# A change to a kernel

A Trainium2 kernel in raw Bass. Each change is traced through the code before it is run; then its result is given, and at the end why.

## The inputs

From the reference program:

~~~python
D_MODEL = 2048
BATCH = 1
SEQ = 128
DEPTH = 4
DEC_BATCH = 1
DEC_SEQ = 256
PAST_LEN = 128
GRID_W = 64
N_MIXERS = 3
N_A = (DEPTH + 2) // 3
N_B = (DEPTH + 1) // 3
N_C = DEPTH // 3
NORM_EPS = 1e-6
MLA_HEADS = 16
QK_NOPE = 128
QK_ROPE = 64
V_HEAD = 128
KV_LORA = 512
MLA_WIDTH = MLA_HEADS * V_HEAD
MLA_NQ = MLA_HEADS * (QK_NOPE + QK_ROPE)
MLA_IN = MLA_NQ + KV_LORA + QK_ROPE + MLA_WIDTH
ROPE_BASE = 10000.0
Q_BLOCK = 128
S5_WIDTH = D_MODEL
S5_GROUP = 16
S5_GROUPS = S5_WIDTH // S5_GROUP
S5_STATE = 64
DT_MIN = 1e-3
DT_MAX = 1e-1
GLA_HEADS = 4
GLA_DK = D_MODEL // 2 // GLA_HEADS
GLA_DV = D_MODEL // GLA_HEADS
GATE_RANK = 16
GATE_NORM = 16.0
GLA_CHUNK = 64
GLA_NK = GLA_HEADS * GLA_DK
GLA_NV = GLA_HEADS * GLA_DV
GLA_IN = 2 * GLA_NK + 2 * GLA_NV + 2 * GATE_RANK
kernel_name = "hybrid_diffusion_mla_s5_gla_step"
~~~

The reference program's inputs, by name, type and shape:

~~~text
x_prompt: float32 [1, 128, 2048]
x_sample: float32 [1, 256, 2048]
cache_mla_ckv: float32 [1, 2, 128, 512]
cache_mla_krope: float32 [1, 2, 128, 64]
state_s5: float32 [1, 1, 2, 128, 64, 2]
state_gla: float32 [1, 1, 2, 4, 256, 512]
c: float32 [1, 2048]
c_ctx: float32 [2048]
ada_w: float32 [4, 2048, 6144]
ada_b: float32 [4, 6144]
norm_pre: float32 [4, 2048]
norm_post: float32 [4, 2048]
mla_w_in: float32 [2, 2048, 5696]
mla_kv_norm: float32 [2, 512]
mla_w_ukv: float32 [2, 512, 4096]
mla_w_out: float32 [2, 2048, 2048]
s5_w_in: float32 [1, 2048, 4096]
s5_a_re: float32 [1, 2, 128, 64]
s5_a_im: float32 [1, 2, 128, 64]
s5_log_dt: float32 [1, 2, 128]
s5_b_re: float32 [1, 2, 128, 64, 16]
s5_b_im: float32 [1, 2, 128, 64, 16]
s5_c_re: float32 [1, 2, 128, 16, 64]
s5_c_im: float32 [1, 2, 128, 16, 64]
s5_d: float32 [1, 2048]
s5_w_glu: float32 [1, 2048, 2048]
s5_b_glu: float32 [1, 2048]
s5_w_out: float32 [1, 2048, 2048]
gla_w_in: float32 [1, 2048, 6176]
gla_w_g2: float32 [1, 2, 16, 1024]
gla_b_g: float32 [1, 2, 1024]
gla_norm: float32 [1, 512]
gla_w_out: float32 [1, 2048, 2048]
~~~

## The kernel

This version passes the check below. Parts that the changes do not touch are left out, as marked.

~~~python
from contextlib import ExitStack
import numpy as np
import concourse.bass as bass
from concourse import mybir
ALU = mybir.AluOpType
ACT = mybir.ActivationFunctionType
AX = mybir.AxisListType
F32 = mybir.dt.float32
U32 = mybir.dt.uint32
F32R = mybir.dt.float32r
P = 128
D = 2048
KT = D // P
CTX, LAT, PAST = 128, 256, 128
TOK = CTX + LAT
NT = TOK // P
COND = ((0, 0, CTX), (1, CTX, TOK))
TILE_COND = (0, 1, 1)
DEPTH = 4
EPS = 1e-6
GC = 512
HEADS, NOPE, ROPE, VH, LORA = 16, 128, 64, 128, 512
NQ = HEADS * (NOPE + ROPE)
KEYS = CTX + LAT + PAST
SM_SCALE = float(NOPE + ROPE) ** -0.5
ROPE_BASE, GRID_W = 10000.0, 64
SG, SC, SN, ST = 128, 16, 64, 8
SCH = TOK // ST
SCX = CTX // ST
GH, GDK, GDV, GRANK, GCH = 4, 256, 512, 16, 64
# ... lines 31 to 42 left out
    half = ROPE // 2
# ... lines 44 to 52 left out
        first = d % half < half // 2
# ... lines 54 to 81 left out
    at, n = {}, ADA_START
# ... lines 83 to 90 left out
def ring_order(layers):
    after_ = ada_after(layers)
    ring = [("ada", a, s) for a in range(ADA_START) for s in range(4)]
    for name, groups, _ in layer_jobs(layers):
        for g in range(groups):
            for s in range(4):
                ring.append((name, g, s))
                if (name, g) in after_:
                    ring.append(("ada", after_[name, g], s))
# ... lines 100 to 111 stand in the diff
    with ctx:
        def sb(name, shape, dt=F32):
            return ctx.enter_context(nc.sbuf_tensor(name, shape, dt))
        def sem(name):
            return ctx.enter_context(nc.semaphore(name))
        raw = sb("raw", [P, 4, 4, GC])
        with nc.sbuf_tensor("w_hi", [P, 2, 4, GC], F32R) as w_hi, nc.sbuf_tensor("w_lo", [P, 2, 4, GC], F32R) as w_lo:
            pass
        mrow = sb("mrow", [P, 8 * 2 * GC])
        ident = sb("ident", [P, P])
        vecs = sb("vecs", [P, 4, P])
        mod = sb("mod", [P, DEPTH, 48, 2])
        silu_pad = sb("silu_pad", [P, 2 * KT + 30])
        silu_c = silu_pad[:, 0:2 * KT].rearrange("p (k c) -> p k c", c=2)
        small = sb("small", [P, 64])
        arena = sb("arena", [P, ARENA])
        with nc.sbuf_tensor("hT_lo", [P, KT, TOK], F32R) as hT_lo, nc.sbuf_tensor("hT_hi", [P, KT, TOK], F32R) as hT_hi:
            pass
        scratch = sb("scratch", [P, 2 * KT * TOK])
        h32 = scratch[:, 0:KT * TOK].rearrange("p (a b) -> p a b", a=KT)
# ... lines 132 to 138 left out
        def nth(l):
            return sum(1 for m in layers if m < l and m % 3 == l % 3)
        def view(at, *shape):
            n = int(np.prod(shape))
            assert at + n <= ARENA, (at, shape)
            v = arena[:, at:at + n]
            if len(shape) == 2:
                return v.rearrange("p (a b) -> p a b", a=shape[0])
            if len(shape) == 3:
                return v.rearrange("p (a b c) -> p a b c", a=shape[0], b=shape[1])
            if len(shape) == 5:
                return v.rearrange("p (a b c d e) -> p a b c d e", a=shape[0], b=shape[1], c=shape[2], d=shape[3])
            if len(shape) == 4:
                return v.rearrange("p (a b c d) -> p a b c d", a=shape[0], b=shape[1], c=shape[2])
            return v
        banks = [ctx.enter_context(nc.psum_tensor(f"bank{i}", [P, 512], F32)) for i in range(8)]
# ... lines 155 to 162 left out
        h_ready = sem("h_ready")
        h_hi_ready = sem("h_hi_ready")
        sums_ready = sem("sums_ready")
        bank_taken = [sem(f"bank_taken{m}") for m in range(4)]
        stage_done = sem("stage_done")
# ... lines 168 to 173 left out
        stage_names = stage_list(layers)
        def after(name):
            return 3 * (stage_names.index(name) + 1)
# ... lines 177 to 179 left out
            def at(self, name):
                assert stage_names[self.n] == name, (stage_names[self.n], name)
                self.eng.drain().then_inc(stage_done, 1)
                self.n += 1
                self.eng.wait_ge(stage_done, 3 * self.n)
        def chunk(name, g, s):
            return DENSE[name, g, s]
        def taken_before(name, g, m):
            return sum(banks_used(k[0]) > m for k in groups_[:groups_.index((name, g))])
# ... lines 189 to 216 left out
        def load_job(sp, name, groups, weight, col0, cols=GC):
            load_parts(sp, name, weight, col0, cols, 0, 4 * groups)
        def load_parts(sp, name, weight, col0, cols, first, end):
            wv = weight.rearrange("(s k p) n -> s p k n", k=4, p=P)
# ... lines 221 to 229 stand in the diff
                        pe.wait_ge(bank_taken[m], taken_before(name, g, m))
                    if s == 0 and bank_wait:
                        bank_wait(m)
                    for k in range(4):
                        kt = 4 * s + k
                        first, last = kt == 0, kt == KT - 1
                        if tiles is not None:
                            width = tiles[m]
                            at = sum(tiles[:m])
                            for n, (wp, hp) in enumerate(((w_hi, hT_hi), (w_hi, hT_lo), (w_lo, hT_hi))):
                                mm = nc.tensor.matmul(banks[m][0:width, 0:TOK], wp[:, slot, k, at:at + width],
                                                      hp[:, kt, :], start=(first and n == 0), stop=(last and n == 2))
                        else:
                            for n, (hp, wp) in enumerate(((hT_hi, w_hi), (hT_hi, w_lo), (hT_lo, w_hi))):
                                mm = nc.tensor.matmul(banks[m][:, 0:cols], hp[:, kt, m * P:(m + 1) * P],
                                                      wp[:, slot, k, 0:cols],
                                                      start=(first and n == 0), stop=(last and n == 2))
                    if s == 3:
# ... lines 248 to 253 stand in the diff
                    pe_ada_part(pe, ADA_AFTER[name, g], s)
                if between:
                    between(s)
        def pe_ada_part(pe, a, s):
# ... lines 258 to 260 left out
            for k in range(4):
                at = 2 * (4 * s + k)
                mm = nc.tensor.matmul(banks[4][32 * k:32 * k + 32, :], silu_pad[:, at:at + 32], raw_of("ada", a, s)[:, k, :],
# ... lines 264 to 268 left out
        def pe_ada_turn(pe, a):
            pe.wait_ge(ada_copied, a + 1)
            if a - 1 in ADA_READ:
                pe.wait_ge(ada_turned, a + ada_reads(a))
            for j in range(4):
                at = 8 * (a % ADA_LAYER) + 2 * j
                nc.tensor.matmul(banks[5][:, at:at + 2], ada_rows(a)[:, j * P:(j + 1) * P], ada_pick, start=True, stop=True)
            nc.tensor.drain().then_inc(ada_turned, 1)
# ... lines 277 to 327 left out
        def stream(eng, name, write=None, between=None, ahead=None):
            groups = [j[1] for j in jobs if j[0] == name][0]
            for g in range(groups):
                for s in range(1, 5):
                    if ahead:
                        ahead(g, s)
                    if s < 4:
                        split_chunk(eng, name, g, s)
                    else:
                        split_next(eng, name, g)
                    if s == 1 and eng == "act" and (name, g - 1) in ADA_AFTER:
                        act_ada(ADA_AFTER[name, g - 1])
                    if between:
                        between(g, s)
                if write:
                    write(g)
            if eng == "act" and (name, groups - 1) in ADA_AFTER:
                act_ada(ADA_AFTER[name, groups - 1])
        def bank_ready(eng, name, g, m):
            eng.wait_ge(sums_ready, SUMS[name, g] + m + 1)
# ... lines 348 to 353 stand in the diff
                h_splits[eng] += 1
                if eng == "act":
                    nc.scalar.activation(hT_hi[:, k, :], h32[:, k, :], ACT.Copy)
# ... lines 357 to 363 stand in the diff
               "norm_post": (1, 0), "gla_b_g": (1, 64), "ada0": (2, 0), "ada1": (3, 0)}
        rows_v = view(6656, 4, P)
        def vec(name, at=0, n=16):
# ... lines 367 to 386 left out
        v_sb = scratch[:, 10240:12288].rearrange("p (b t v) -> p b t v", b=2, t=4)
# ... lines 388 to 400 stand in the diff
        sm = small[:, 16:24]
        eps_c = small[:, 63:64]
# ... lines 403 to 416 left out
        G_scale = view(22752, KT, 2)
        INPUT_LOADS = 12
        rows_zero = sem("rows_zero")
        result_out = sem("result_out")
        MLA_LOADS = 7
        def pe_program(pe):
            st = Stages(nc.tensor)
            pe.wait_ge(inputs_in, 16 * INPUT_LOADS)
            for a in range(4):
                mm = nc.tensor.transpose(banks[0][:, a * P:(a + 1) * P], rows_v[:, a, :], ident[:, :])
            mm.then_inc(rows_turned, 1)
            pe.wait_ge(silu_ready, 1)
            for a in range(ADA_START):
                pe_ada(pe, a)
# ... lines 431 to 469 stand in the diff
                    if (g, s) == (4, 0):
                        pe_ada_turn(pe, 11)
                    pe_s5_ahead(pe, 4 * g + s)
                return step if l == 0 else None
# ... lines 474 to 480 stand in the diff
                group_sums(pe, f"gate{l}", g, [P] * 4, between=lambda s, g=g: pe_keys(pe, l, 4 * g + s))
# ... lines 482 to 484 left out
        def pe_keys(pe, l, n):
            base = nth(l)
# ... lines 487 to 557 left out
        heads_done = sem("heads_done")
# ... lines 559 to 576 left out
        def pe_attention(pe, st, l):
# ... lines 578 to 617 left out
            for h in range(HEADS):
# ... lines 619 to 634 left out
                pe.wait_ge(kv_copied, 2 * base + 4 * pair + 4)
                if h:
                    pe.wait_ge(heads_done, n)
                v_ = v_sb[:, pair % 2, :, hh * VH:(hh + 1) * VH]
                nc.tensor.matmul(banks[6][:, 0:CTX], v_[:, 0, :], pT[:, 0, 0:CTX], start=True, stop=True)
                for kk in range(3):
# ... lines 641 to 649 stand in the diff
            act.wait_ge(vecs_ready, 1)
# ... lines 651 to 654 left out
            for a in range(ADA_START):
                act_ada(a)
                act_s5_fills(act, a)
# ... lines 658 to 708 stand in the diff
                    bank_ready(nc.scalar, f"q{l}", g, m)
                    act_copy(qn[:, 2 * g + m, :], banks[m][:, 0:TOK])
# ... lines 711 to 714 left out
            def ahead(g, s):
                if l == 0:
                    act_s5_ahead(act, 4 * g + s - 1)
# ... lines 718 to 753 left out
            for h in range(HEADS):
# ... lines 755 to 758 left out
                act.wait_ge(probsT_ready, base + h + 1)
                act_copy(pT[:, 1:3, :], banks[4][:, :].rearrange("p (a b) -> p a b", a=2))
# ... lines 761 to 769 stand in the diff
            nc.vector.memset(silu_pad[:, 2 * KT:], 0.0)
# ... lines 771 to 779 left out
# ... lines 780 to 836 stand in the diff
                nc.vector.tensor_copy(qr[:, g, :], banks[2][:, 0:TOK])
                bank_free(nc.vector, 2)
# ... lines 839 to 890 left out
            for h in range(HEADS):
# ... lines 892 to 897 left out
                dve.wait_ge(probsT_ready, base + h + 1)
# ... lines 899 to 903 left out
# ... lines 904 to 913 stand in the diff
        g_gate = view(6144, GH, 2, 2, TOK)
        g_res = view(6144, KT, TOK)
# ... lines 916 to 937 left out
        x_back = sem("x_back")
# ... lines 939 to 962 left out
        g_gated = sem("g_gated")
        g_ctx_stored = sem("g_ctx_stored")
        def pe_gla(pe, st, l):
# ... lines 966 to 979 left out
            def after_unit(h):
                def wait(m):
                    if m < NT:
                        pe.wait_ge(g_o_normed, NT * h + m + 1)
                    else:
                        pe.wait_ge(g_sc_act, 2 * h + 2)
                return wait
            def turning(h):
                def between(s):
                    if s < 2:
# ... lines 990 to 996 stand in the diff
                group_sums(pe, f"va{l}", g, None)
            pe_unit(pe, l, 0)
            group_sums(pe, f"r0_{l}", 0, [P] * 4, bank_wait=after_unit(0))
            pe_unit(pe, l, 1)
            group_sums(pe, f"r1_{l}", 0, [P] * 4, bank_wait=after_unit(1), between=turning(0))
# ... lines 1002 to 1006 left out
            group_sums(pe, f"r2_{l}", 0, [P] * 4, bank_wait=after_unit(2))
            pe_unit(pe, l, 3)
            group_sums(pe, f"r3_{l}", 0, [P] * 4, bank_wait=after_unit(3), between=turning(2))
            for q in range(4):
# ... lines 1011 to 1019 stand in the diff
                pe.wait_ge(g_o_normed, NT * (h + 1))
                pe.wait_ge(g_sc_act, 2 * (h + 1))
                pe.wait_ge(g_sc_dve, 2 * (h + 1))
            if q >= 2:
                pe.wait_ge(g_gated, n - 1)
            for t in range(NT):
                mm = nc.tensor.transpose(banks[6 + q % 2][:, t * P:(t + 1) * P], g_o[h % 2][:, t, q * P:(q + 1) * P], ident[:, :])
# ... lines 1027 to 1086 left out
        def act_gla(act, st, l):
            def qk_write(name, which, h):
                def write(g):
                    if h:
                        act.wait_ge(g_o_turned, 4 * (h - 1))
                    for m in range(2):
                        bank_ready(nc.scalar, f"{name}{l}", g, m)
                        act_copy(g_qk[:, 0, which, m, :], banks[m][:, 0:TOK])
                        bank_free(nc.scalar, m)
                return write
            def v_write(name):
                def write(g):
                    for t in range(2):
                        bank_ready(nc.scalar, f"{name}{l}", g, t)
                        act_copy(g_v[:, g, t, :], banks[t][:, :])
                        bank_free(nc.scalar, t)
                return write
            def r_write(h):
                def write(g):
                    for m in range(4):
                        bank_ready(nc.scalar, f"r{h}_{l}", g, m)
                        nc.scalar.activation(g_res[:, 4 * h + m, :], banks[m][:, 0:TOK], ACT.Silu)
                        nc.scalar.drain().then_inc(g_r_ready, 1)
                        nc.scalar.drain().then_inc(bank_taken[m], 1)
# ... lines 1111 to 1131 left out
                def between(g, s):
                    if g == group and s == 2:
                        decays(h, 0)
                    if g == group and s == 3:
                        decays(h, 1)
# ... lines 1137 to 1159 left out
            act_unit(act, 2)
# ... lines 1161 to 1169 stand in the diff
                first, second = slice(d * GCH, (d + 1) * GCH), slice((1 - d) * GCH, (2 - d) * GCH)
# ... lines 1171 to 1174 left out
            act_copy(g_kdT, banks[3][:, :].rearrange("p (d n) -> p d n", d=2)).then_inc(g_kd_copied, 1)
# ... lines 1176 to 1184 left out
        def dve_gla(dve, st, l):
# ... lines 1186 to 1192 left out
                def write(g):
                    if h:
                        dve.wait_ge(g_o_turned, 4 * h)
                    for m in range(2, 4):
                        bank_ready(v, f"{name}{l}", g, m)
                        v.tensor_copy(g_qk[:, 1, which, m - 2, :], banks[m][:, 0:TOK])
                        bank_free(v, m)
                return write
            def v_write(name):
                def write(g):
                    bank_ready(v, f"{name}{l}", g, 2)
                    v.tensor_copy(g_v[:, g, 2, :], banks[2][:, :])
                    bank_free(v, 2)
# ... lines 1206 to 1277 left out
            def gate(h, half):
                for q in (2 * half, 2 * half + 1):
                    dve.wait_ge(g_o_turned, 4 * h + q + 1)
                    dve.wait_ge(g_r_ready, 4 * h + q + 1)
                    v.tensor_tensor(g_res[:, 4 * h + q, :], banks[6 + q % 2][:, 0:TOK], g_res[:, 4 * h + q, :], ALU.mult)\
                        .then_inc(g_gated, 1)
# ... lines 1284 to 1320 left out
            dve_unit(dve, 2)
# ... lines 1322 to 1335 stand in the diff
            for d in range(2):
# ... lines 1337 to 1350 left out
            for t in range(NT):
                dve.wait_ge(g_ssq_ready, NT * h + t + 1)
# ... lines 1353 to 1355 left out
                                       in1=g_gamma, op0=ALU.mult, op1=ALU.mult).then_inc(g_o_normed, 1)
# ... lines 1357 to 1370 stand in the diff
                nc.gpsimd.dma_start(g_w2[d * GRANK:(d + 1) * GRANK, d, :], w["gla_w_g2"][0, d]).then_inc(g_small, 16)
            nc.gpsimd.dma_start(g_mask, consts["gla_mask"]).then_inc(g_small, 16)
            nc.gpsimd.dma_start(g_edge, consts["gla_edge"]).then_inc(g_small, 16)
            nc.gpsimd.dma_start(g_gamma, w["gla_norm"][0:1, :].broadcast_to([P, GDV])).then_inc(g_small, 16)
# ... lines 1375 to 1393 left out
        first_junk = mrow[:, 4096:6144]
# ... lines 1395 to 1686 left out
        def dve_s5_out_weights(dve, hb):
# ... lines 1688 to 1700 left out
            for d in range(2):
# ... lines 1702 to 1704 left out
                last = v.scalar_tensor_tensor(out=im, in0=im, scalar=-1.0, in1=t[:, 0], op0=ALU.mult, op1=ALU.subtract)
# ... lines 1706 to 1789 left out
        SCE = SCH + 2
        s5_u = view(12800, SG, SCE)
        s5_z = view(12800, KT, TOK)
        s5_gate_back = view(6400, KT, TOK)
# ... lines 1794 to 1830 left out
# ... lines 1831 to 1837 stand in the diff
# ... lines 1838 to 1882 left out
# ... lines 1883 to 1889 stand in the diff
# ... lines 1890 to 1900 left out
            for half in range(2):
                for d in range(2):
                    for r in range(2):
                        at = 64 * d + 32 * half
# ... lines 1905 to 1918 stand in the diff
# ... lines 1919 to 1970 left out
        def act_s5(act, st, l):
# ... lines 1972 to 2004 left out
# ... lines 2005 to 2023 stand in the diff
# ... lines 2024 to 2059 left out
        def dve_s5(dve, st, l):
# ... lines 2061 to 2087 left out
            dve.wait_ge(state_turned, 1)
# ... lines 2089 to 2106 stand in the diff
            nc.gpsimd.dma_start(ident[:, :], consts["ident"]).then_inc(inputs_in, 16)
# ... lines 2108 to 2125 left out
            for l in layers:
# ... lines 2127 to 2132 left out
                    pool_mla(pool, l)
# ... lines 2134 to 2146 stand in the diff
            nc.gpsimd.dma_start(gamma, w["mla_kv_norm"][j:j + 1, :].broadcast_to([P, LORA])).then_inc(small_in, 16)
# ... lines 2148 to 2150 left out
            pool.wait_ge(kv_normed, nth(l) + 1)
            nc.gpsimd.dma_start(outs[2][0, j], ckv_sb[:, 0, :]).then_inc(stored, 16)
# ... lines 2153 to 2155 left out
        def sp_program(sp):
# ... lines 2157 to 2159 left out
            for l in layers:
# ... lines 2161 to 2178 left out
                if l % 3 == 2:
                    w_in = w["gla_w_in"][j]
                    load_job(sp, f"glr{l}", 1, w_in, 2 * GH * GDK + 2 * D, 2 * GRANK)
                    for pair, name in enumerate("ab"):
                        load_job(sp, f"q{name}{l}", 1, w_in, pair * GC)
                        load_job(sp, f"k{name}{l}", 1, w_in, GH * GDK + pair * GC)
                        load_job(sp, f"v{name}{l}", 2, w_in, 2 * GH * GDK + 2 * pair * GC)
# ... lines 2186 to 2191 stand in the diff
        block.gpsimd(pool_program)
# ... lines 2193 to 2197 left out
_OUTS = [(1, CTX, D), (1, LAT, D), (1, 2, CTX, LORA), (1, 2, CTX, ROPE), (1, 1, 2, SG, SN, 2), (1, 1, 2, GH, GDK, GDV)]
# ... lines 2199 to 2206 left out
    outs = [nc.dram_tensor(f"out_{i}", shape, F32, kind="ExternalOutput").ap() for i, shape in enumerate(_OUTS)]
# ... lines 2208 to 2211 left out
~~~

## The check

Each version is built for the chip and then run in the instruction-level simulator with its race detector on. The run must end, and the outputs must be finite and agree with the reference within bounds. A version can fail by a data race, a semaphore race, a deadlock, NaN or inf, wrong values, a read of memory that it has not written, or a refusal by the build. The simulator fills memory that was never written with NaN and refuses most reads of bytes that still belong to an earlier tile.

## Change 1, to the kernel above

~~~diff
--- before.py
+++ after.py
@@ -100,12 +100,9 @@
     return ring
 def stage_list(layers):
     names = []
-    kinds = {0: ("attended", "split"),
-             1: ("projected", "gated_y", "glu", "split"), 2: ("attended", "split")}
     for l in layers:
-        names += [f"norm{l}.{s}" for s in ("stats", "scales", "scaled", "turned0", "copied0", "turned1", "copied1", "split")]
-        names += [f"mix{l}.{s}" for s in kinds[l % 3]]
-        names += [f"out{l}.{s}" for s in ("gate_copied", "projected", "stats", "rstd", "added")]
+        if l % 3 == 1:
+            names.append(f"mix{l}.projected")
     return names
 def build(nc, ins, outs, consts, layers=range(DEPTH)):
     ctx = ExitStack()
@@ -221,9 +218,11 @@
             for n in range(first, end):
                 g, s = n // 4, n % 4
                 load_part(sp, name, g, s, wv[s, :, :, col0 + g * cols:col0 + (g + 1) * cols], cols)
-        def group_sums(pe, name, g, tiles, cols=GC, bank_wait=None, between=None, ahead=None):
+        def group_sums(pe, name, g, tiles, cols=GC, bank_wait=None, between=None, ahead=None, inputs=None):
             for s in range(4):
                 pe.wait_ge(lo_ready, chunk(name, g, s) + 1)
+                if inputs:
+                    pe.wait_ge(h_lo_ready, h_quarter(inputs, s))
                 slot = chunk(name, g, s) % 2
                 for m in range(banks_used(name)):
                     if s == 0 and taken_before(name, g, m):
@@ -248,6 +247,9 @@
                         mm.then_inc(sums_ready, 1)
                 if s < 3:
                     mm.then_inc(chunk_used, 1)
+                if s == 0 and bank_wait:
+                    for m in range(4, 8):
+                        bank_wait(m)
                 if ahead:
                     ahead(s)
                 if (name, g) in ADA_AFTER:
@@ -348,6 +350,10 @@
         def bank_free(eng, m):
             eng.drain().then_inc(bank_taken[m], 1)
         h_splits = {"act": 0, "dve": 0}
+        h_lo_ready = sem("h_lo_ready")
+        H_SETS = [f"{kind}{l}" for l in layers for kind in (("norm", "y", "mix") if l % 3 == 1 else ("norm", "mix"))]
+        def h_quarter(name, q):
+            return 4 * H_SETS.index(name) + q + 1
         def split_h(eng, quarters=range(4), h32=h32):
             for q in quarters:
                 k = slice(4 * q, 4 * q + 4)
@@ -357,7 +363,7 @@
                     nc.scalar.drain().then_inc(h_hi_ready, 1)
                 else:
                     nc.vector.wait_ge(h_hi_ready, h_splits[eng])
-                    nc.vector.tensor_tensor(hT_lo[:, k, :], h32[:, k, :], hT_hi[:, k, :], ALU.subtract)
+                    nc.vector.tensor_tensor(hT_lo[:, k, :], h32[:, k, :], hT_hi[:, k, :], ALU.subtract).then_inc(h_lo_ready, 1)
         def act_copy(out, in_):
             return nc.scalar.activation(out, in_, ACT.Copy)
         VEC = {"c_ctx": (0, 0), "c": (0, 16), "b_glu": (0, 32), "d": (0, 48), "norm_pre": (0, 64),
@@ -388,13 +394,25 @@
         o_sb = view(0, NT, D)
         gate_bc = view(6144, 2, D)
         sq_junk = view(10240, D)
-        xn = view(0, NT, D)
         G_small = view(12544, KT, 2)
         p_sb = view(tmp0 + 4096, 2, 3, LAT + PAST)
         pT = view(tmp0 + 6400, 4, LAT)
         ss = small[:, 0:3]
         ss_parts = small[:, 32:44].rearrange("p (t g) -> p t g", t=NT)
+        ss_rest = small[:, 24:27]
+        rs2 = small[:, 52:55]
+        root_diag = view(15360, NT, P)
         gates_ready = sem("gates_ready")
+        gate_spread = sem("gate_spread")
+        gate_taken = sem("gate_taken")
+        out_squared = sem("out_squared")
+        parts_ready = sem("parts_ready")
+        out_root_ready = sem("out_root_ready")
+        x_root_ready = sem("x_root_ready")
+        diag_ready = sem("diag_ready")
+        norm_turned = sem("norm_turned")
+        norm_taken = [sem("norm_taken_act"), sem("norm_taken_dve")]
+        glu_ready = sem("glu_ready")
         x_added = sem("x_added")
         rs = small[:, 3:6]
         mx = small[:, 8:16]
@@ -431,39 +449,48 @@
                 pe_s5_fills(pe, a)
             pe_ada_turn(pe, ADA_START - 1)
             for l in layers:
-                pe_norm(pe, st, l)
+                pe_norm(pe, l)
                 [pe_mla, pe_s5, pe_gla][l % 3](pe, st, l)
-                pe_out(pe, st, l)
-        def pe_norm(pe, st, l):
-            st.at(f"norm{l}.stats")
-            st.at(f"norm{l}.scales")
-            st.at(f"norm{l}.scaled")
-            for half in range(2):
-                for k in range(8 * half, 8 * half + 8):
-                    for t in range(NT):
-                        nc.tensor.transpose(banks[k % 8][:, t * P:(t + 1) * P], xn[:, t, k * P:(k + 1) * P],
-                                            ident[:, :])
-                st.at(f"norm{l}.turned{half}")
-                st.at(f"norm{l}.copied{half}")
-            st.at(f"norm{l}.split")
-        def pe_spread_gate(pe, l):
+                pe_out(pe, l)
+        def turned_tile(k, t):
+            return banks[k % 8][:, 384:512] if k >= 8 and t == 0 else banks[k % 8][:, t * P:(t + 1) * P]
+        def turned_latents(k):
+            return banks[k % 8][:, CTX:TOK]
+        def pe_norm(pe, l):
+            def turn(k, t):
+                return nc.tensor.matmul(turned_tile(k, t), x[:, t, k * P:(k + 1) * P], root_diag[:, t, :],
+                                        start=True, stop=True, skip_group_check=True)
+            for t in range(NT):
+                pe.wait_ge(diag_ready, NT * (parked(l) - 1) + t + 1)
+                for k in range(KT if t == 0 else 8):
+                    mm = turn(k, t)
+                    if t == NT - 1:
+                        mm.then_inc(norm_turned, 1)
+            for k in range(8, KT):
+                pe.wait_ge(norm_taken[k % 2], 8 * (parked(l) - 1) + (k - 8) // 2 + 1)
+                turn(k, 1)
+                turn(k, 2).then_inc(norm_turned, 1)
+        def first_banks(l):
+            def wait(m):
+                nc.tensor.wait_ge(norm_taken[m % 2], 8 * (parked(l) - 1) + 4 + m // 2 + 1)
+            return wait
+        def pe_spread_gate(pe, l, q):
             pe.wait_ge(gates_ready, parked(l))
             for c in range(2):
-                for k in range(KT):
-                    nc.tensor.matmul(banks[c * 4 + k // 4][:, (k % 4) * P:(k % 4 + 1) * P],
-                                     G_small[:, k, c:c + 1].broadcast_to([P, P]), ident[:, :],
-                                     start=True, stop=True)
-        def pe_out(pe, st, l):
-            st.at(f"out{l}.gate_copied")
-            def last_turned(s):
-                if l == 0 and s == 0:
-                    pe_ada_turn(pe, 23)
+                if q:
+                    pe.wait_ge(gate_taken, 8 * (parked(l) - 1) + 2 * q + c - 1)
+                for k in range(4 * q, 4 * q + 4):
+                    mm = nc.tensor.matmul(banks[6 + c][:, (k % 4) * P:(k % 4 + 1) * P],
+                                          G_small[:, k, c:c + 1].broadcast_to([P, P]), ident[:, :], start=True, stop=True)
+                mm.then_inc(gate_spread, 1)
+        def pe_out(pe, l):
             for g in range(4):
-                group_sums(pe, f"out{l}", g, None, between=last_turned if g == 3 else None)
-            st.at(f"out{l}.projected")
-            st.at(f"out{l}.stats")
-            st.at(f"out{l}.rstd")
-            st.at(f"out{l}.added")
+                def between(s, g=g):
+                    if g == 0:
+                        pe_spread_gate(pe, l, s)
+                    if (l, g, s) == (0, 3, 0):
+                        pe_ada_turn(pe, 23)
+                group_sums(pe, f"out{l}", g, None, between=between, inputs=f"mix{l}" if g == 0 else None)
         def pe_mla(pe, st, l):
             def ahead(g):
                 def step(s):
@@ -474,7 +501,8 @@
             def between(g):
                 return (lambda s: pe_s5_between(pe, 4 * g + s)) if l == 0 else None
             for g in range(8):
-                group_sums(pe, f"q{l}", g, [P] * 3, between=between(g), ahead=ahead(g))
+                group_sums(pe, f"q{l}", g, [P] * 3, bank_wait=first_banks(l) if g == 0 else None, between=between(g), ahead=ahead(g),
+                           inputs=f"norm{l}" if g == 0 else None)
             group_sums(pe, f"ckv{l}", 0, None, between=between(8), ahead=ahead(8))
             group_sums(pe, f"krope{l}", 0, [P])
             for g in range(4):
@@ -641,9 +669,6 @@
                     nc.tensor.matmul(banks[6][:, CTX:TOK], v_[:, 1 + kk, :], pT[:, 1 + kk, :],
                                      start=(kk == 0), stop=(kk == 2))
                 nc.tensor.drain().then_inc(heads_ready, 1)
-            st.at(f"mix{l}.attended")
-            pe_spread_gate(pe, l)
-            st.at(f"mix{l}.split")
         def act_program(act):
             st = Stages(nc.scalar)
             act.wait_ge(inputs_in, 16 * INPUT_LOADS)
@@ -658,51 +683,54 @@
                 if a == ADA_START - 2:
                     act.wait_ge(x_in, 32)
                     for t in range(NT):
-                        nc.scalar.activation(first_junk, x[:, t, :], ACT.Square, accum_out=ss[:, t:t + 1])
-                        nc.scalar.drain()
+                        act_root_of_x(act, t, first_junk)
             split_next("act", None, 0)
             for l in layers:
-                act_norm(act, st, l)
+                act_norm(act, l)
                 [act_mla, act_s5, act_gla][l % 3](act, st, l)
-                act_out(act, st, l)
-        def act_norm(act, st, l):
-            nc.scalar.activation(rs, ss, ACT.Sqrt, scale=1.0 / D, bias=eps_c)
-            st.at(f"norm{l}.stats")
-            st.at(f"norm{l}.scales")
-            st.at(f"norm{l}.scaled")
+                act_out(act, l)
+        def act_norm(act, l):
             if l == layers[0]:
                 act.wait_ge(bc_stored, 16)
-            for half in range(2):
-                st.at(f"norm{l}.turned{half}")
-                for k in range(8 * half, 8 * half + 8, 2):
-                    for c, a, b in COND:
-                        nc.scalar.activation(h32[:, k, a:b], banks[k % 8][:, a:b], ACT.Identity,
-                                             scale=G_scale[:, k, c:c + 1], bias=mod[:, l, k, c:c + 1])
-                st.at(f"norm{l}.copied{half}")
-                split_h("act", range(2 * half, 2 * half + 2))
-            st.at(f"norm{l}.split")
-        def act_out(act, st, l):
-            for b in range(0, 8, 2):
-                act_copy(gate_bc[:, b // 4, (b % 4) * 512:(b % 4 + 1) * 512], banks[b][:, :])
-            st.at(f"out{l}.gate_copied")
+            n = parked(l) - 1
+            for q in range(4):
+                for k in (4 * q, 4 * q + 2):
+                    act.wait_ge(norm_turned, KT * n + k + 1)
+                    nc.scalar.activation(h32[:, k, 0:CTX], turned_tile(k, 0), ACT.Identity,
+                                         scale=G_scale[:, k, 0:1], bias=mod[:, l, k, 0:1])
+                    nc.scalar.activation(h32[:, k, CTX:TOK], turned_latents(k), ACT.Identity,
+                                         scale=G_scale[:, k, 1:2], bias=mod[:, l, k, 1:2]).then_inc(norm_taken[0], 1)
+                act.wait_ge(norm_taken[1], 8 * n + 2 * q + 2)
+                nc.scalar.drain()
+                split_h("act", [q])
+        def act_root_of_x(act, t, junk):
+            nc.scalar.activation(junk, x[:, t, :], ACT.Square, accum_out=ss[:, t:t + 1])
+            nc.scalar.drain()
+            nc.scalar.activation(rs2[:, t:t + 1], ss[:, t:t + 1], ACT.Sqrt, scale=1.0 / D, bias=eps_c).then_inc(x_root_ready, 1)
+        def act_out(act, l):
+            n = parked(l) - 1
+            nc.scalar.activation(small[:, 62:63], eps_c, ACT.Sqrt)
+            def x_root(t):
+                if l != layers[-1]:
+                    act.wait_ge(x_added, NT * n + t + 1)
+                    act_root_of_x(act, t, sq_junk)
             def write(g):
                 for t in range(NT):
                     bank_ready(nc.scalar, f"out{l}", g, t)
-                    act_copy(o_sb[:, t, g * GC:(g + 1) * GC], banks[t][:, :])
                     nc.scalar.activation(sq_junk[:, t * GC:(t + 1) * GC], banks[t][:, :], ACT.Square,
                                          accum_out=ss_parts[:, t, g:g + 1])
-                    bank_free(nc.scalar, t)
+                    nc.scalar.drain().then_inc(out_squared, 1)
+                    if g == 3:
+                        if t == 0:
+                            act.wait_ge(parts_ready, n + 1)
+                        nc.scalar.activation(rs[:, t:t + 1], ss_parts[:, t, 3:4], ACT.Sqrt, scale=1.0 / D,
+                                             bias=ss_rest[:, t:t + 1]).then_inc(out_root_ready, 1)
+                        if t == 1:
+                            x_root(0)
+                if g == 3:
+                    x_root(1)
+                    x_root(2)
             stream("act", f"out{l}", write)
-            st.at(f"out{l}.projected")
-            st.at(f"out{l}.stats")
-            nc.scalar.activation(rs, ss, ACT.Sqrt, scale=1.0 / D, bias=eps_c)
-            st.at(f"out{l}.rstd")
-            if l != layers[-1]:
-                for t in range(NT):
-                    act.wait_ge(x_added, NT * (parked(l) - 1) + t + 1)
-                    nc.scalar.activation(sq_junk, x[:, t, :], ACT.Square, accum_out=ss[:, t:t + 1])
-                    nc.scalar.drain()
-            st.at(f"out{l}.added")
         def act_mla(act, st, l):
             def q_write(g):
                 for m in range(2):
@@ -761,9 +789,8 @@
                 nc.scalar.drain().then_inc(probsT_copied, 1)
                 if h % 2 and h < 14:
                     split_pair("act", l, (h + 3) // 2)
-            st.at(f"mix{l}.attended")
+            act.wait_ge(heads_done, base + HEADS)
             split_h("act")
-            st.at(f"mix{l}.split")
         def dve_program(dve):
             st = Stages(nc.vector)
             nc.vector.memset(eps_c, EPS)
@@ -780,57 +807,79 @@
             dve_s5_fills(dve)
             dve_ada(7, ((0, 0, 32),))
             split_next("dve", None, 0)
+            dve_scales(layers[0])
+            for t in range(NT):
+                dve_diag(dve, 0, t)
             for l in layers:
-                dve_norm(dve, st, l)
+                dve_norm(dve, l)
                 [dve_mla, dve_s5, dve_gla][l % 3](dve, st, l)
-                dve_out(dve, st, l)
-        def dve_norm(dve, st, l):
-            st.at(f"norm{l}.stats")
-            nc.vector.reciprocal(rs, rs)
+                dve_out(dve, l)
+        def dve_scales(l):
             nc.vector.scalar_tensor_tensor(out=G_scale, in0=mod[:, l, 16:32, :], scalar=1.0,
                                            in1=vec("norm_pre", 16 * l).unsqueeze(2).broadcast_to([P, KT, 2]),
                                            op0=ALU.add, op1=ALU.mult)
-            st.at(f"norm{l}.scales")
-            for t in range(NT):
-                nc.vector.tensor_scalar(xn[:, t, :], x[:, t, :], rs[:, t:t + 1], None, ALU.mult)
-            st.at(f"norm{l}.scaled")
+        def dve_diag(dve, n, t):
+            v = nc.vector
+            dve.wait_ge(x_root_ready, NT * n + t + 1)
+            v.reciprocal(rs2[:, t:t + 1], rs2[:, t:t + 1])
+            v.drain()
+            v.tensor_scalar(root_diag[:, t, :], ident[:, :], rs2[:, t:t + 1], None, ALU.mult).then_inc(diag_ready, 1)
+        def dve_norm(dve, l):
+            n = parked(l) - 1
             if l == layers[0]:
                 dve.wait_ge(bc_stored, 16)
-            for half in range(2):
-                st.at(f"norm{l}.turned{half}")
-                for k in range(8 * half + 1, 8 * half + 8, 2):
-                    for c, a, b in COND:
-                        nc.vector.tensor_scalar(h32[:, k, a:b], banks[k % 8][:, a:b], G_scale[:, k, c:c + 1],
-                                                mod[:, l, k, c:c + 1], ALU.mult, ALU.add)
-                st.at(f"norm{l}.copied{half}")
-                split_h("dve", range(2 * half, 2 * half + 2))
-            st.at(f"norm{l}.split")
+            def take(k):
+                dve.wait_ge(norm_turned, KT * n + k + 1)
+                nc.vector.tensor_scalar(h32[:, k, 0:CTX], turned_tile(k, 0), G_scale[:, k, 0:1], mod[:, l, k, 0:1], ALU.mult, ALU.add)
+                nc.vector.tensor_scalar(h32[:, k, CTX:TOK], turned_latents(k), G_scale[:, k, 1:2], mod[:, l, k, 1:2],
+                                        ALU.mult, ALU.add).then_inc(norm_taken[1], 1)
+            for k in (1, 3, 5, 7):
+                take(k)
+            split_h("dve", [0])
+            for k in (9, 11):
+                take(k)
+            split_h("dve", [1])
+            for k in (13, 15):
+                take(k)
+            split_h("dve", [2, 3])
         def dve_gates(l):
             nc.vector.tensor_tensor(G_small, mod[:, l, 32:48, :],
                                     vec("norm_post", 16 * l).unsqueeze(2).broadcast_to([P, KT, 2]), ALU.mult)
             nc.vector.drain().then_inc(gates_ready, 1)
-        def dve_out(dve, st, l):
-            for b in range(1, 8, 2):
-                nc.vector.tensor_copy(gate_bc[:, b // 4, (b % 4) * 512:(b % 4 + 1) * 512], banks[b][:, :])
-            st.at(f"out{l}.gate_copied")
-            def last_read(g, s):
-                if l == 0 and g == 3 and s == 2:
+        def dve_out(dve, l):
+            v, n = nc.vector, parked(l) - 1
+            def between(g, s):
+                at = 4 * g + s - 2
+                if 0 <= at < 4:
+                    for c in range(2):
+                        dve.wait_ge(gate_spread, 8 * n + 2 * at + c + 1)
+                        v.tensor_copy(gate_bc[:, c, at * GC:(at + 1) * GC], banks[6 + c][:, :]).then_inc(gate_taken, 1)
+                if (l, g, s) == (0, 3, 2):
                     dve_ada(23, ((1, 36, 48),))
-            stream("dve", f"out{l}", None, last_read)
-            st.at(f"out{l}.projected")
-            nc.vector.reduce_sum(ss, ss_parts, AX.X)
-            st.at(f"out{l}.stats")
-            st.at(f"out{l}.rstd")
-            nc.vector.reciprocal(rs, rs)
-            nc.vector.drain()
-            dve.wait_ge(x_back, 16 * parked(l))
-            for t in range(NT):
-                nc.vector.scalar_tensor_tensor(out=o_sb[:, t, :], in0=o_sb[:, t, :], scalar=rs[:, t:t + 1],
-                                               in1=gate_bc[:, TILE_COND[t], :], op0=ALU.mult, op1=ALU.mult)
-                nc.vector.drain()
-                nc.vector.tensor_tensor(x[:, t, :], x[:, t, :], o_sb[:, t, :], ALU.add)
-                nc.vector.drain().then_inc(x_added, 1)
-            st.at(f"out{l}.added")
+                if (g, s) == (3, 3) and l != layers[-1]:
+                    dve_scales(l + 1)
+            def write(g):
+                for t in range(NT):
+                    dve.wait_ge(out_squared, 4 * NT * n + NT * g + t + 1)
+                    v.tensor_tensor(o_sb[:, t, g * GC:(g + 1) * GC], banks[t][:, :],
+                                    gate_bc[:, TILE_COND[t], g * GC:(g + 1) * GC], ALU.mult).then_inc(bank_taken[t], 1)
+                    if g == 3:
+                        dve.wait_ge(out_root_ready, NT * n + t + 1)
+                        v.reciprocal(rs[:, t:t + 1], rs[:, t:t + 1])
+                        if t == 0:
+                            dve.wait_ge(x_back, 16 * parked(l))
+                        v.drain()
+                        v.scalar_tensor_tensor(out=x[:, t, :], in0=o_sb[:, t, :], scalar=rs[:, t:t + 1], in1=x[:, t, :],
+                                               op0=ALU.mult, op1=ALU.add).then_inc(x_added, 1)
+                        if t and l != layers[-1]:
+                            dve_diag(dve, n + 1, t - 1)
+                if g == 2:
+                    v.reduce_sum(ss_rest, ss_parts[:, :, 0:3], AX.X)
+                    v.drain()
+                    v.tensor_scalar(ss_rest, ss_rest, 1.0 / D, EPS, ALU.mult, ALU.add).then_inc(parts_ready, 1)
+                if g == 3 and l != layers[-1]:
+                    dve_diag(dve, n + 1, 2)
+            stream("dve", f"out{l}", write, between)
         def dve_mla(dve, st, l):
             def q_write(g):
                 bank_ready(nc.vector, f"q{l}", g, 2)
@@ -904,10 +953,8 @@
                 if h % 2 and h < 14:
                     split_pair("dve", l, (h + 3) // 2)
             gate_head(HEADS - 1)
-            st.at(f"mix{l}.attended")
             dve_gates(l)
             split_h("dve")
-            st.at(f"mix{l}.split")
         g_qk = view(0, 2, 2, 2, TOK)
         g_o = [view(1536 * hh, NT, GDV) for hh in range(2)]
         g_v = view(3072, 2, NT, GDV)
@@ -990,7 +1037,7 @@
                         pe_turn_o(pe, h, 2 * s)
                         pe_turn_o(pe, h, 2 * s + 1)
                 return between
-            group_sums(pe, f"glr{l}", 0, [2 * GRANK])
+            group_sums(pe, f"glr{l}", 0, [2 * GRANK], bank_wait=first_banks(l), inputs=f"norm{l}")
             group_sums(pe, f"qa{l}", 0, [P] * 4, between=qa_between)
             group_sums(pe, f"ka{l}", 0, [P] * 4, between=ka_between)
             for g in range(2):
@@ -1011,9 +1058,6 @@
                 pe_turn_o(pe, 3, q)
             if l + 1 < DEPTH:
                 pe_ada_turn(pe, ADA_LAYER * (l + 2) - 1)
-            st.at(f"mix{l}.attended")
-            pe_spread_gate(pe, l)
-            st.at(f"mix{l}.split")
         def pe_turn_o(pe, h, q):
             n = 4 * h + q
             if q == 0:
@@ -1161,9 +1205,9 @@
             stream("act", f"r2_{l}", r_write(2), head_decays(3, 0))
             act_unit(act, 3)
             stream("act", f"r3_{l}", r_write(3))
-            st.at(f"mix{l}.attended")
-            split_h("act", h32=g_res)
-            st.at(f"mix{l}.split")
+            for q in range(4):
+                act.wait_ge(g_gated, 4 * q + 4)
+                split_h("act", [q], g_res)
         def act_unit(act, h):
             act.wait_ge(g_att_ready, h + 1)
             for d in range(2):
@@ -1322,14 +1366,14 @@
             stream("dve", f"r2_{l}", None, lambda g, s: prepare(3, s))
             dve_unit(dve, 3)
             stream("dve", f"r3_{l}", None, lambda g, s: gate(2, s - 1) if s < 3 else None)
-            for half in range(2):
-                gate(3, half)
+            split_h("dve", [0], g_res)
+            gate(3, 0)
+            split_h("dve", [1], g_res)
+            gate(3, 1)
             if l + 1 < DEPTH:
                 dve_ada(ADA_LAYER * (l + 2) - 1, ((l + 1, 0, 48),))
-            st.at(f"mix{l}.attended")
             dve_gates(l)
-            split_h("dve", h32=g_res)
-            st.at(f"mix{l}.split")
+            split_h("dve", [2, 3], g_res)
         def dve_unit(dve, h):
             v = nc.vector
             dve.wait_ge(g_att_ready, h + 1)
@@ -1357,14 +1401,15 @@
         def parked(l):
             return sum(1 for m in layers if m <= l)
         def park_x(pool, l):
-            pool.wait_ge(stage_done, after(f"norm{l}.stats"))
+            if l != layers[0]:
+                pool.wait_ge(x_added, NT * (parked(l) - 1))
             nc.gpsimd.dma_start(x_dram.rearrange("t p d -> p t d"), x).then_inc(x_saved, 16)
             pool.wait_ge(x_saved, 16 * parked(l))
         def fetch_x(pool, l):
-            pool.wait_ge(stage_done, after(f"mix{l}.split"))
+            pool.wait_ge(h_lo_ready, h_quarter(f"mix{l}", 3))
             nc.gpsimd.dma_start(x, x_dram.rearrange("t p d -> p t d")).then_inc(x_back, 16)
         def pool_gla(pool, l):
-            pool.wait_ge(stage_done, after(f"norm{l}.copied1"))
+            pool.wait_ge(h_lo_ready, h_quarter(f"norm{l}", 3))
             nc.gpsimd.memset(g_w2[0:2 * GRANK, :, :], 0.0).then_inc(g_w2_zero, 1)
             pool.wait_ge(g_w2_zero, 1)
             for d in range(2):
@@ -1831,7 +1876,7 @@
         state_copied = sem("state_copied")
         state_stored = sem("state_stored")
         def pool_s5(pool, l):
-            pool.wait_ge(stage_done, after(f"norm{l}.copied1"))
+            pool.wait_ge(h_lo_ready, h_quarter(f"norm{l}", 3))
             nc.gpsimd.dma_start(st_rows, w["state_s5"].rearrange("a b d (g h) n r -> (a b d g) (h n r)", h=2))\
                 .then_inc(h0_in, 16)
             nc.gpsimd.memset(s5_u[:, :, SCH:SCE], 0.0).then_inc(u_zero, 1)
@@ -1883,7 +1928,9 @@
         def pe_s5(pe, st, l):
             for name in ("u", "gate"):
                 for g in range(4):
-                    group_sums(pe, f"{name}{l}", g, [P] * 4)
+                    first = (name, g) == ("u", 0)
+                    group_sums(pe, f"{name}{l}", g, [P] * 4, bank_wait=first_banks(l) if first else None,
+                               inputs=f"norm{l}" if first else None)
             pe_ada_turn(pe, 31)
             st.at(f"mix{l}.projected")
             pe.wait_ge(h0_in, 16)
@@ -1905,14 +1952,10 @@
                         nc.tensor.matmul(banks[7][at:at + 32, r * P:(r + 1) * P], hs[half][:, 49 - d, d, r, :], ident[:, :],
                                          start=True, stop=True, skip_group_check=True)
             nc.tensor.drain().then_inc(state_turned, 1)
-            st.at(f"mix{l}.gated_y")
             for g in range(4):
-                group_sums(pe, f"glu{l}", g, [P] * 4)
+                group_sums(pe, f"glu{l}", g, [P] * 4, inputs=f"y{l}" if g == 0 else None)
             if l + 1 < DEPTH:
                 pe_ada_turn(pe, ADA_LAYER * (l + 2) - 1)
-            st.at(f"mix{l}.glu")
-            pe_spread_gate(pe, l)
-            st.at(f"mix{l}.split")
         def pe_contributions(pe, k):
             pe.wait_ge(wk_in[k % 4], 16 * (k // 4 + 1))
             if k >= 2:
@@ -2005,19 +2048,17 @@
             act_take_outputs(act, 15)
             nc.scalar.drain()
             split_h("act")
-            st.at(f"mix{l}.gated_y")
             def glu_write(g):
                 for m in range(4):
                     bank_ready(nc.scalar, f"glu{l}", g, m)
                     nc.scalar.activation(s5_z[:, 4 * g + m, :], banks[m][:, 0:TOK], ACT.Sigmoid,
                                          bias=vec("b_glu", 4 * g + m, 1))
                     bank_free(nc.scalar, m)
+                nc.scalar.drain().then_inc(glu_ready, 1)
             stream("act", f"glu{l}", glu_write)
-            st.at(f"mix{l}.glu")
             for q in range(4):
                 act.wait_ge(h_ready, 4 * nth(l) + q + 1)
-                split_h("act", [q])
-            st.at(f"mix{l}.split")
+                split_h("act", [q], s5_z)
         def act_take_outputs(act, k):
             act.wait_ge(y_turned, k + 1)
             nc.scalar.activation(h32[:, k, :].rearrange("p (c j) -> p j c", j=ST),
@@ -2089,18 +2130,16 @@
             v.tensor_copy(st_out.rearrange("p (n r) -> p r n", r=2), banks[7][:, 0:2 * P].rearrange("p (r n) -> p r n", r=2))
             v.drain().then_inc(state_copied, 1)
             split_h("dve")
-            st.at(f"mix{l}.gated_y")
-            stream("dve", f"glu{l}")
+            def gated(q):
+                dve.wait_ge(glu_ready, 4 * nth(l) + q + 1)
+                k = slice(4 * q, 4 * q + 4)
+                v.tensor_tensor(s5_z[:, k, :], s5_z[:, k, :], s5_gate_back[:, k, :], ALU.mult).then_inc(h_ready, 1)
+            stream("dve", f"glu{l}", None, lambda g, s: gated(g - 1) if g and s == 2 else None)
             if l + 1 < DEPTH:
                 dve_ada(ADA_LAYER * (l + 2) - 1, ((l + 1, 0, 48),))
-            st.at(f"mix{l}.glu")
+            gated(3)
             dve_gates(l)
-            for q in range(4):
-                k = slice(4 * q, 4 * q + 4)
-                v.tensor_tensor(h32[:, k, :], s5_z[:, k, :], s5_gate_back[:, k, :], ALU.mult)
-                v.drain().then_inc(h_ready, 1)
-            split_h("dve")
-            st.at(f"mix{l}.split")
+            split_h("dve", h32=s5_z)
         def pool_program(pool):
             xp = w["x_prompt"].rearrange("b t d -> (b t) d")
             xs = w["x_sample"].rearrange("b (a t) d -> (b t) a d", t=P)
@@ -2134,13 +2173,9 @@
                 if l % 3 == 2:
                     pool_gla(pool, l)
                 fetch_x(pool, l)
-            pool.wait_ge(stage_done, after(stage_names[-1]))
-            nc.gpsimd.dma_start(outs[0].rearrange("b t d -> (b t) d"), x[:, 0, :]).then_inc(result_out, 16)
-            nc.gpsimd.dma_start(outs[1].rearrange("b (a t) d -> (b t) a d", t=P), x[:, 1:3, :]).then_inc(result_out, 16)
-            pool.wait_ge(result_out, 32)
         def pool_mla(pool, l):
             j = l // 3
-            pool.wait_ge(stage_done, after(f"norm{l}.copied1"))
+            pool.wait_ge(h_lo_ready, h_quarter(f"norm{l}", 3))
             nc.gpsimd.dma_start(ckv_sb[:, 3, :], w["cache_mla_ckv"][0, j]).then_inc(small_in, 16)
             for d in range(2):
                 nc.gpsimd.dma_start(kr_sb[:, 3, d * ROPE:(d + 1) * ROPE], w["cache_mla_krope"][0, j]).then_inc(small_in, 16)
@@ -2186,6 +2221,11 @@
                         for h in (2 * pair, 2 * pair + 1):
                             load_job(sp, f"r{h}_{l}", 1, w_in, 2 * GH * GDK + D + h * GC)
                     load_job(sp, f"out{l}", 4, w["gla_w_out"][j], 0)
+            for t in range(NT):
+                sp.wait_ge(x_added, NT * (len(layers) - 1) + t + 1)
+                to = outs[0][0] if t == 0 else outs[1][0, (t - 1) * P:t * P, :]
+                nc.sync.dma_start(to, x[:, t, :]).then_inc(result_out, 16)
+            sp.wait_ge(result_out, 16 * NT)
         block.tensor(pe_program)
         block.scalar(act_program)
         block.vector(dve_program)
~~~

### Trace

**Step 1. Hunks in order.**
- `stage_list`: only `mix{l}.projected` of the S5 layer remains as a three-engine barrier.
- `group_sums`: gains `inputs` (a wait on `h_lo_ready`) and `bank_wait(4..7)` after s = 0.
- `split_h`: DVE's subtract increments `h_lo_ready`; `H_SETS` and `h_quarter` number the sets.
- Buffers: `xn` goes; `ss_rest` (small 24:27), `rs2` (52:55), `root_diag` (arena 15360:15744) and new semaphores come.
- `pe_norm`: transposes `x` by a matmul against `root_diag`, banks 0–7, gated by `diag_ready` and `norm_taken`.
- `pe_spread_gate`/`pe_out`: gate quarters in banks 6 and 7, inside group 0 of out.
- `act_norm`, `act_out`, `dve_norm`, `dve_out`: semaphore chains; output scaling straight from banks 0–2; `dve_diag` for the next layer starts inside `dve_out`.
- MLA, S5, GLA: barriers removed; `heads_done`, `g_gated`, `glu_ready` order the splits; S5 gates in place in `s5_z`.
- Pool and SP: `park_x`, `fetch_x` and per-layer loads wait on `x_added` or `h_lo_ready`; SP stores the results.

**Step 2. Do the `h_lo_ready` counts match?** For layers 0–3 `H_SETS` is norm0, mix0, norm1, y1, mix1, norm2, mix2, norm3, mix3. Each set gets four DVE splits. `h_quarter("mix0", 3)` = 4·1 + 4 = 8, which is the eighth increment. `y1` quarter 0 waits for 13, after three sets of four. Only DVE increments it. The counts agree.

**Step 3. Norm transposes inside one layer.** At t = 0 PE writes k = 0..15: k < 8 to columns 0:128, k ≥ 8 to 384:512 of bank k−8. At t = 2, k = 0..7 increments `norm_turned` to 8. ACT waits `KT*n + k + 1`, so k = 0 needs 1. PE's k = 8 waits `norm_taken[0]` ≥ 1, given after ACT read bank 0; k = 15 waits `norm_taken[1]` ≥ 4, which is DVE's k = 7. No matmul here accumulates, so the Trainium skill's page on PSUM makes the cleared `has_written` bits harmless: the data bytes stay. DVE takes 1, 3, 5, 7 before split 0, whose wait needs ACT's quarter 0, and that needs only two DVE takes. No cycle there.

**Step 4. Can hT be overwritten while PE still reads it?** In S5, ACT's mix splits come after `stream("act", "glu")`, whose `write(3)` waits for bank 3 of glu group 3, the last PE read of the y set. hT_lo follows through `h_hi_ready`. In MLA, `heads_done` ≥ base + 16 comes after the projections. Both are ordered.

**Step 5. Gate spreading.** PE at group 0, s = 1 waits `gate_taken` ≥ 1 and then 2; DVE gives these at (0, 2), after splitting chunk 2, which needs only chunk 0's slot. DVE's fourth quarter is taken at (1, 1) and first read in `write(3)`; `write(2)` has a `v.drain()` between. No deadlock, and the same-engine read is drained.

**Step 6. The tail of out, group 3, layer 0 (n = 0).** ACT's `write(3)`:
- t = 0: Square of bank 0, `out_squared` = 10, wait `parts_ready` ≥ 1, `out_root_ready` = 1.
- t = 1: Square of bank 1, `out_squared` = 11, `out_root_ready` = 2, then `x_root(0)`, which waits `x_added` ≥ 1 and raises `x_root_ready` to 4.
- t = 2: only now Square of bank 2, `out_squared` = 12.

DVE's `write(3)`:
- t = 0: multiplies bank 0, updates x, `x_added` = 1.
- t = 1: waits 11, multiplies bank 1, `x_added` = 2, then `if t and l != layers[-1]: dve_diag(dve, n + 1, t - 1)`, that is tile 0: waits `x_root_ready` ≥ 4, raises `diag_ready` to 4.
- t = 2: waits `out_squared` ≥ 12, then reads `banks[2][:, :]` and frees it.

Every wait listed here is met by an earlier step of the other engine, so the two do not hang each other in this tail.

**Step 7. What does `diag_ready` = 4 release on PE?** `pe_norm(1)` begins with `pe.wait_ge(diag_ready, NT * (parked(l) - 1) + t + 1)`, 3·1 + 0 + 1 = 4. PE has finished out group 3. It then runs `for k in range(KT if t == 0 else 8)`: k = 0 writes bank 0, k = 1 bank 1, k = 2 writes `banks[2][:, 0:128]`, and later k = 10 writes `banks[2][:, 384:512]`.

Banks 0 and 1 are free: ACT's Squares precede `x_root(0)` and DVE's multiplies precede its diag. Bank 2 still holds the projection of token tile 2, columns 1536:2048. Is anything between `diag_ready` = 4 and k = 2 that waits for it? `pe_norm` is printed whole: its waits are `diag_ready` and, only from the second loop, `norm_taken`. The `bank_taken` wait lives in `group_sums`, which PE reaches after the norm. The removed `out{l}.projected` and `out{l}.added` barriers were what kept bank 2 safe.

So DVE's bank 2 multiply is queued after the very increment that lets PE overwrite it, and ACT's Square of bank 2 is also unordered with PE. The first needs only DVE's t = 2 against three short PE column writes. Both a PE-write/engine-read bank collision, which the Trainium skill's PSUM page says the hardware does not arbitrate, and overwritten projection values are possible.

**Step 8. Other places, briefly.** Banks 4 and 5 at the same point: `dve_ada(23)` at (3, 2) precedes the diag on DVE; whether out group 3 carries an ada chunk rests on left-out `ada_after`. `park_x` for the first layer now waits for nothing in its printed lines, while x is signalled by `x_in`; whether the pool waits for it elsewhere is in left-out lines. `root_diag` lies inside `s5_z` (12800:18944), but is rewritten only after the DVE split of `s5_z` and read before `s5_u` is filled, which waits `h_quarter("norm1", 3)`. `sq_junk` over `g_res` is protected by the out sums' `inputs` wait at s = 3.

**Step 9. Forecast.** Counts and cycles hold; the fault is bank 2 at each layer boundary, where PE's next norm writes with no ordering against the last readers of the output projection. It follows from printed lines alone and is reported as unordered accesses before any wrong value is compared. The forecast is a data race in PSUM bank 2.

Verdict before the run: it fails with a data race (chance of passing: 5 in 100).

### Result

The version failed with a data race.

~~~text
PsumBankConflict: PSUM bank conflict (core 0): PE WRITE(bank2) and the earlier Activation READ(bank2) both use PSUM bank 2, partitions 0-31, and nothing orders them: the earlier instruction is Activation instruction #449 and engine PE is only synchronized with Activation instructions through #448.
Prior Instruction I-19465 : ACT Activation wait:S[sums_ready]>=56 out=[dt.float32@arena_set+11264:[[22816, 128], [1, 512]], dt.float32@small_set+43:[[64, 128], [1, 1]]] in=[dt.float32@bank2_set:[[512, 128], [1, 512]], 0, 1, 0] func=ActivationFunctionType.Square 
Current Instruction I-5562 :  PE Matmult out=[dt.float32@bank2_set:[[512, 128], [1, 128]]] in=[dt.float32@arena_set+15360:[[22816, 128], [1, 128]], dt.float32@arena_set+16640:[[22816, 128], [1, 128]]] start_tensor_calc=True stop_tensor_calc=True tile_size=(128, 128) tile_position=(0, 0) 
~~~

## Trying a fix

Step 7 found this: the prior Activation instruction #449 is the Square of bank2, and PE's 128-column Matmult into bank2 is `turn(2, 0)`. PE needs the third `x_added`, which follows DVE's drained bank 2 multiply and, through `out_squared`, ACT's Square; waiting at k = 2 leaves banks 0 and 1 early.

~~~diff
--- before.py
+++ after.py
@@ -464,4 +464,6 @@
                 pe.wait_ge(diag_ready, NT * (parked(l) - 1) + t + 1)
                 for k in range(KT if t == 0 else 8):
+                    if (t, k) == (0, 2) and l != layers[0]:
+                        pe.wait_ge(x_added, NT * (parked(l) - 1))
                     mm = turn(k, t)
                     if t == NT - 1:
~~~

For layer 1 the count is 3, given by DVE's t = 2 update after both reads of bank 2. That update needs only ACT's third Square and root, and neither waits for the new norm, so no cycle forms. Later increments follow PE's next output sums. The remaining risk is a later fault in S5 or GLA that the first stop hid, chiefly in arena reuse or ada work on left-out lines. Chance of passing: 77 in 100.

The patched version passed the check.

The run confirms that the bank 2 fault is gone in the simulator; the patched version was not run on a chip. The patch is a cure. It orders slightly more than needed: turns 2 to 15 of tile 0 also wait for tile 2's x update, where `bank_taken[2]` would do. "That update needs only ACT's third Square and root" is false: DVE's `dve_diag` before it also waits for `x_root(0)`.

## Why change 1 failed

The rule is in the message, and the Trainium skill's PSUM page agrees: two engines that use one bank and quadrant must be ordered, since the chip does not arbitrate them. Before the change the `out{l}.projected` barrier and those after it kept the bank from the next norm. A chip could be harmed by a collision or by overwritten projection columns; whether they overlap in time was not run.

The trace in hindsight. The forecast was right. Step 7 decided it, on the tail order set out in step 6, and both hold. The message confirms the layer 0 boundary and names the ACT Square, which step 7 listed second after DVE's multiply.

Step 8 left two doubts on left-out lines: an ada chunk in out group 3, and `park_x` waiting for nothing in the first layer. The patched version keeps both pieces of code. Its wait now stands before k = 4 and 5 as well, but the third `x_added` does not cover an `act_ada` that ACT would run at the end of `stream`. The run passed, so in the simulator neither doubt is a fault; for a chip that is not run.

To carry over. When a barrier is replaced by a semaphore raised partway through a loop over banks, list every bank the released engine writes next, and check that each write comes after the last access to that bank on every other engine, either through that increment or through a further wait before the write.
